# A change to a kernel

A Trainium2 kernel in raw Bass. Each change is traced through the code before it is run; then its result is given, and at the end why.

## The inputs

From the reference program:

~~~python
D_MODEL = 1024
BATCH = 1
SEQ = 128
DEPTH = 2
DEC_BATCH = 1
DEC_SEQ = 256
PAST_LEN = 128
GRID_W = 64
EPS = 1e-6
HEADS_A = 4
DK_A = 128
DV_A = 128
CONV_K = 5
CHUNK_A = 64
HEADS_B = 4
DK_B = 64
DV_B = 128
CHUNK_B = 64
HEADS_C = 8
KV_HEADS_C = 2
HEAD_DIM_C = 64
GROUP_C = HEADS_C // KV_HEADS_C
WINDOW = 128
Q_BLOCK = 128
ROPE_BASE = 10000.0
N_EXPERTS = 16
D_EXPERT = 512
EC_CAPACITY = 2
ADA_CHUNKS = 6
IN_SIZES = (
    HEADS_A * DK_A, HEADS_A * DK_A, HEADS_A * DV_A, HEADS_A * DV_A,
    HEADS_A, HEADS_A, HEADS_A, HEADS_A,
    HEADS_B * DK_B, HEADS_B * DK_B, HEADS_B * DV_B, HEADS_B * DV_B,
    HEADS_B, HEADS_B, HEADS_B, HEADS_B,
    HEADS_C * HEAD_DIM_C, KV_HEADS_C * HEAD_DIM_C, KV_HEADS_C * HEAD_DIM_C,
    D_MODEL, D_MODEL, D_MODEL,
)
N_IN = sum(IN_SIZES)
CONV_CH_A = 2 * HEADS_A * DK_A + HEADS_A * DV_A
kernel_name = "hybrid_diffusion_delta_mlstm_swa_ec_step"
~~~

The reference program's inputs, by name, type and shape:

~~~text
x_prompt: float32 [1, 128, 1024]
x_sample: float32 [1, 256, 1024]
cache_attn_k: float32 [1, 2, 128, 2, 64]
cache_attn_v: float32 [1, 2, 128, 2, 64]
state_delta: float32 [1, 2, 2, 4, 128, 128]
state_mlstm_c: float32 [1, 2, 2, 4, 64, 128]
state_mlstm_n: float32 [1, 2, 2, 4, 64]
state_mlstm_m: float32 [1, 2, 2, 4]
c: float32 [1, 1024]
c_ctx: float32 [1024]
ada_w: float32 [2, 1024, 6144]
ada_b: float32 [2, 6144]
norm1_g: float32 [2, 1024]
norm2_g: float32 [2, 1024]
w_in: float32 [2, 1024, 7456]
conv_qkv_a: float32 [2, 5, 1536]
delta_a_log: float32 [2, 2, 4]
delta_dt_bias: float32 [2, 2, 4]
delta_norm_g: float32 [2, 128]
mlstm_i_bias: float32 [2, 2, 4]
mlstm_f_bias: float32 [2, 2, 4]
mlstm_norm_g: float32 [2, 128]
attn_sink: float32 [2, 8]
w_branch_a: float32 [2, 512, 1024]
w_branch_b: float32 [2, 512, 1024]
w_branch_c: float32 [2, 512, 1024]
w_out: float32 [2, 1024, 1024]
w_router: float32 [2, 1024, 16]
w_expert_gate: float32 [2, 16, 1024, 512]
w_expert_up: float32 [2, 16, 1024, 512]
w_expert_down: float32 [2, 16, 512, 1024]
final_norm_g: float32 [1024]
~~~

## The kernel

This version passes the check below. Parts that the changes do not touch are left out, as marked.

~~~python
from contextlib import ExitStack
import concourse.bass as bass
from concourse import mybir
F32 = mybir.dt.float32
ALU = mybir.AluOpType
ACT = mybir.ActivationFunctionType
AX = mybir.AxisListType.X
D = 1024
KT = D // 128
SEQ, DSEQ, PAST = 128, 256, 128
N = SEQ + DSEQ
TILES = N // 128
GROUPS = ((0, 0, SEQ), (1, SEQ, N))
DEPTH = 2
EPS = 1e-6
H = 4
CH = 64
DKB, VA = 64, 132
CONV_K = 5
PADW = 2 + SEQ + 4 + DSEQ + 2
HC, DC = 8, 64
NE = 16
CAP_S, CAP_P = 2 * DSEQ // NE, 2 * SEQ // NE
ROWS = CAP_S + CAP_P
SLOT_E = 64
NEG = -1.0e30
ADA_BLOCKS = 6 * D // 512
C_QA, C_GATE_A, C_QB, C_VB, C_OB, C_GATE_B, C_QC, C_KC, C_G = 0, 2048, 2064, 2576, 3088, 3600, 3616, 4128, 4384
RING = 4
MIX_BLOCKS = 3 * 3 + 2
HEAD_BLOCKS = ADA_BLOCKS + 9
ADA_GROUPS = 3
PLAIN_BLOCKS = HEAD_BLOCKS + MIX_BLOCKS
LAYER_BLOCKS = PLAIN_BLOCKS + 3 * NE
Q_BLOCK = ADA_BLOCKS + 7 + 3
def loads_in_slot(last):
    return sum(8 if i == Q_BLOCK else 1 for i in range(last % RING, last + 1, RING))
E_UNROLL = 4
assert PLAIN_BLOCKS % RING == 0 and (3 * E_UNROLL) % RING == 0
BATCHES = ((0, 0, 0), (0, 1, 0), (1, 0, 1), (2, 0, 1), (2, 1, 1), (1, 1, 1))
NB = len(BATCHES)
LEVELS = (1, 2, 4, 8, 16, 32)
class Track:
    def __init__(self, sem, steps, base):
        self.sem, self.steps, self.made, self.base = sem, list(steps), 0, base
        self.per = len(self.steps)
        self.number = {s: i + 1 for i, s in enumerate(self.steps)}
        assert len(self.number) == self.per
    def at(self, l, step):
        return l * self.per + self.base + self.number[step]
    def before(self, l):
        return l * self.per + self.base
    def mark(self, step):
        assert self.steps[self.made % self.per] == step, (self.steps[self.made % self.per], step)
        self.made += 1
        return self.sem
    def looped(self, turns, body):
        self.made += (turns - 1) * body
# ... lines 59 to 100 left out
    where, cols, at = {}, [], 0
# ... lines 102 to 106 left out
def build_step(nc, args):
# ... lines 108 to 113 left out
    with ExitStack() as ctx:
        def sb(name, words):
            return ctx.enter_context(nc.sbuf_tensor(name, [128, words], F32))
        def sem(name):
            return ctx.enter_context(nc.semaphore(name))
        PS = ctx.enter_context(nc.psum_tensor("PS", [128, 8, 512], F32))
# ... lines 120 to 123 left out
        mod_b = sb("mod", 48 * 2)
# ... lines 125 to 130 left out
        ada_rows = sb("ada_rows", 512)
        small = sb("small", 1696)
        arena = sb("arena", 22304)
        xT = xT_b[:, :].rearrange("p (k n) -> p k n", k=KT)
        hT = hT_b[:, :].rearrange("p (k n) -> p k n", k=KT)
        mod = mod_b[:, :].rearrange("p (c v) -> p c v", v=2)
        def K(name):
            a, n = where[name]
            return const[:, a:a + n]
        def carve(base, at, *shape):
            n = 1
            for s in shape:
                n *= s
            assert at + n <= base.shape[1], (at, n)
            v = base[:, at:at + n]
            if len(shape) == 2:
                v = v.rearrange("p (a b) -> p a b", a=shape[0])
            if len(shape) == 3:
                v = v.rearrange("p (a b c) -> p a b c", a=shape[0], b=shape[1])
            if len(shape) == 4:
                v = v.rearrange("p (a b c d) -> p a b c d", a=shape[0], b=shape[1], c=shape[2])
            return v
        class Place:
            def __init__(self, base, at=0):
                self.base, self.at = base, at
            def __call__(self, *shape):
                n = 1
                for s in shape:
                    n *= s
                v = carve(self.base, self.at, *shape)
                self.at += n
                return v
        def over(ap, axis, n):
            shape = list(ap.shape)
            shape.insert(axis, n)
            return ap.unsqueeze(axis).broadcast_to(shape)
        P = Place(small)
# ... lines 168 to 206 left out
        A = Place(arena)
        yT = [A(H, N) for _ in range(3)]
        phase0 = A.at
        A = Place(arena, phase0)
        qkvT = A(3 * H, N)
        pads = A(4, PADW)
        acc = A(2, PADW - 4)
        states = A(2, 2, H, 128)
        S512 = [A(H, 128) for _ in range(15)]
        (G2, dec, dinc, dstr, vb, kbg, kd, Lm, LT, av, aT, X, XT, Wm, qd) = S512
        A = Place(arena, phase0 - 2 * H * N)
        Mb = [A(H, 128) for _ in range(5)]
        er = A(H, 128)
        uv, wT, vn, Sd = Mb[0:4]
        nrm = acc
        A = Place(arena, phase0)
        qkbT = A(4, N)
        kb_tok = A(TILES, 256)
        v_aug = A(TILES, H, VA)
# ... lines 226 to 233 left out
        A = Place(arena, phase0)
# ... lines 235 to 247 left out
        A = Place(arena, phase0 + KT * N)
# ... lines 249 to 251 left out
        A = Place(arena, 0)
# ... lines 253 to 263 left out
        A = Place(arena, e0 + NE // 2 * D)
# ... lines 265 to 271 left out
        rng = range
        steps = {
            "ring_used": [("block", i) for i in rng(LAYER_BLOCKS)],
            "pre_pe": ["rows", "x"], "pre_act": ["vec", "x"], "pre_dve": ["clear", "x"],
            "ada_pe": ["vec"] + [s for n in rng(3) for s in (("rows", n), ("tr", n))],
            "ada_act": ["vec", "rate"] + [("rows", n) for n in rng(3)], "ada_dve": [("mod", n) for n in rng(3)],
            "nrm_pe": ["ss0", "ss1"], "nrm_act": ["sq0", "sqrt0", "h0", "sq1", "sqrt1", "h1"],
            "nrm_dve": ["rstd0", "xn0", "rstd1", "xn1"],
            "gate_pe": ["proj", "cum"], "gate_act": ["exp", "ln", "ecum"], "gate_dve": ["biased", "lf", "args", "done"],
# ... lines 281 to 295 left out
               + [("s", b, 0), ("vn", b, 1)] + ([("vk", b + 1)] if b + 1 < NB else []) + [("s", b, 1)]
               + ([("qk", b + 1), ("la", b + 1)] if b + 1 < NB else [])],
            "delta_pool": [("m", b) for b in rng(NB)],
            "z_pe": [("z", j) for j in rng(4)] + ["ss"], "z_act": [("z", j) for j in rng(4)] + ["sq", "root"],
            "z_dve": ["root", ("y", 0)],
            "mp_pe": [("qk", j) for j in rng(4)] + [("kt", t) for t in rng(3)] + [("v", t) for t in rng(3)]
            + [("o", t) for t in rng(3)],
# ... lines 303 to 343 left out
        def base(name):
            return RING if name == "ring_used" else 7 if name.startswith("ex_") else 1
        T = {name: Track(sem(name), s, base(name)) for name, s in steps.items()}
# ... lines 347 to 354 left out
        final_stored = sem("final_stored")
        final_pe, final_act, final_dve = sem("final_pe"), sem("final_act"), sem("final_dve")
        apart = {e: sem(f"apart_{e}") for e in ("pe", "pool")}
        ADA_IN_BATCH = {1: 1, 3: 2}
        VEC_LOADS, STORES = 15, 13
        STATE_LOADS = 12
        def prime(eng, kind):
            for name in by_engine[kind]:
                eng.sem_inc(T[name].sem, base(name))
        done = {name: T[name].sem for name in T}
        def at(name, l, step):
            return T[name].at(l, step)
        def at_block(l, eg, i, back=0):
            return at("ring_used", l, ("block", i)) - 3 * back + eg * (3 * E_UNROLL)
        def at_expert(name, l, eg, step, back=0):
            per_expert = T[name].per // NE
            return at(name, l, step) - back * per_expert + eg * (E_UNROLL * per_expert)
        block = ctx.enter_context(nc.Block())
        @block.sync
        def _(sp):
            def load_block(l, i, src, e=None):
                sp.wait_ge(T["ring_used"].sem, l * LAYER_BLOCKS + 1 + i + (0 if e is None else e * 3))
                kt = src.shape[1]
                dst = ring[:, (i % RING) * KT * 512:(i % RING + 1) * KT * 512].rearrange("p (k n) -> p k n", k=kt)
                sp.dma_start(dst[:, :, 0:src.shape[2]], src).then_inc(slot_in[i % RING], 16)
            def rows(w, l, c0, c1):
                return w[ds(l, 1), :, c0:c1].rearrange("a (k p) n -> p (a k) n", p=128)
            sp.dma_start(const[:, :], consts).then_inc(start_in, 16)
# ... lines 383 to 389 left out
                def load_ada(i, n):
                    for b in range(4 * n, 4 * n + 4):
                        load_block(l, i + b % 4, rows(ada_w, l, 512 * b, 512 * b + 512))
                    return i + 4
                def load_merge(i, r, w):
                    load_block(l, i, rows(w, l, 0, D))
                    for h in range(2):
                        c0 = C_G + r * D + 512 * h
                        load_block(l, i + 1 + h, rows(w_in, l, c0, c0 + 512))
                    return i + 3
# ... lines 400 to 438 left out
                def load(dst, src, which=0, slow=False):
                    pool.sem_inc(apart["pool"], 1)
                    pool.dma_start(dst, src, allow_slow_non_contiguous=slow).then_inc((vec_in, state_in, stored)[which], 16)
                    count[which] += 1
                def bcast(dst, src):
                    load(dst, src.partition_broadcast(128) if len(src.shape) == 1 else src.broadcast_to([128] + list(src.shape[1:])))
# ... lines 445 to 511 left out
        def _(pe):
            mm = nc.tensor.matmul
            ident, ones = K("ident"), K("ones")
            def tr(out, in_, n=128):
                return nc.tensor.transpose(out, in_, ident[0:n, 0:n])
            def block_view(i, kt=KT):
                return ring[:, (i % RING) * KT * 512:(i % RING + 1) * KT * 512].rearrange("p (k n) -> p k n", k=kt)
            def landed(l, i, e=None):
                whole = loads_in_slot(LAYER_BLOCKS - RING + i % RING)
                pe.wait_ge(slot_in[i % RING], l * (16 * whole) + 16 * loads_in_slot(i)
                           + (0 if e is None else e * (48 // RING)))
            def used(i):
                return T["ring_used"].mark(("block", i))
            def channels(i, c, out):
                w = block_view(i)
                for k in range(KT):
                    ins = mm(out, w[:, k, 128 * c:128 * c + 128], hT[:, k, :], start=k == 0, stop=k == KT - 1)
                return ins
            def tokens(i, t, out, c0=0, c1=512):
                w = block_view(i)
                for k in range(KT):
                    ins = mm(out, hT[:, k, 128 * t:128 * t + 128], w[:, k, c0:c1], start=k == 0, stop=k == KT - 1)
                return ins
            def column_sums(l, which):
                pe.wait_ge(done["nrm_act"], at("nrm_act", l, f"sq{which}"))
                for k in range(KT):
                    ins = mm(PS[:, 5, 0:N], ones, norm_sq[:, k, :], start=k == 0, stop=k == KT - 1)
                ins.then_inc(T["nrm_pe"].mark(f"ss{which}"), 1)
            prime(pe, "pe")
            pe.wait_ge(start_in, 16 * 6)
            tr(PS[:, 7, 384:408], cond_rows[0:24, :], 24).then_inc(T["pre_pe"].mark("rows"), 1)
            pe.wait_ge(T["pre_act"].sem, T["pre_act"].at(0, "vec"))
            for k in range(KT):
                for t in range(TILES):
# ... lines 546 to 549 left out
            with pe.Fori(0, DEPTH) as l:
                blk = 0
                pe.wait_ge(vec_in, 16 * VEC_LOADS + l * (16 * VEC_LOADS))
                pe.wait_ge(T["cb_dve"].sem, T["cb_dve"].before(l))
                tr(PS[:, 6, 0:125], vec_row[0:125, :], 125).then_inc(T["ada_pe"].mark("vec"), 1)
                column_sums(l, 0)
                def ada_block(blk, n, bank, b):
                    landed(l, blk)
                    w = block_view(blk)
                    for k in range(KT):
                        for q in range(4):
                            ins = mm(PS[32 * q:32 * q + 2, bank, 128 * b:128 * b + 128], condT[:, 2 * k:2 * k + 2],
                                     w[:, k, 128 * q:128 * q + 128], start=k == 0, stop=k == KT - 1)
                    ins.then_inc(used(blk), 1)
                    if b == 3:
                        pe.drain().then_inc(T["ada_pe"].mark(("rows", n)), 1)
                    return blk + 1
                def ada_turn(n, bank):
                    pe.wait_ge(done["ada_act"], at("ada_act", l, ("rows", n)))
                    for b in range(4):
                        ins = tr(PS[:, bank, 128 * b:128 * b + 128], ada_rows[:, 128 * b:128 * b + 128])
                    ins.then_inc(T["ada_pe"].mark(("tr", n)), 1)
                for b in range(4):
                    blk = ada_block(blk, 0, 7, b)
                ada_turn(0, 7)
                pe.wait_ge(done["nrm_act"], at("nrm_act", l, "h0"))
                for t in range(TILES):
# ... lines 577 to 599 left out
                for j in range(8):
                    pe.wait_ge(done["conv_act"], at("conv_act", l, ("sq", j)))
                    mm(PS[:, j, 0:N], ones, (X if j % 2 else XT).rearrange("p h s -> p (h s)")[:, 0:N],
                       start=True, stop=True).then_inc(T["conv_pe"].mark(("ss", j)), 1)
                def heads_of(h):
                    return (2 * h, 2 * h + 1)
                def delta_row(b):
                    pe.wait_ge(done["delta_dve"], at("delta_dve", l, ("g2", b)))
                    mm(PS[:, 0, :], ones, G2.rearrange("p h s -> p (h s)"), start=True, stop=True)\
                        .then_inc(T["delta_pe"].mark(("row", b)), 1)
                def delta_tok(b):
                    t = BATCHES[b][0]
                    tok = slice(128 * t, 128 * t + 128)
                    for h in range(H):
                        tr(PS[:, 1, 128 * h:128 * h + 128], qkvT[:, 4 + h, tok])
                        ins = tr(PS[:, 2, 128 * h:128 * h + 128], qkvT[:, 8 + h, tok])
                    ins.then_inc(T["delta_pe"].mark(("tok", b)), 1)
                def delta_kk(b):
                    t = BATCHES[b][0]
                    tok = slice(128 * t, 128 * t + 128)
                    for h in range(H):
                        mm(PS[:, 3, 128 * h:128 * h + 128], qkvT[:, 4 + h, tok], qkvT[:, 4 + h, tok], start=True, stop=True)
                        ins = mm(PS[:, 4, 128 * h:128 * h + 128], qkvT[:, h, tok], qkvT[:, 4 + h, tok], start=True, stop=True)
                    ins.then_inc(T["delta_pe"].mark(("kk", b)), 1)
                pe.wait_ge(done["conv_dve"], at("conv_dve", l, ("unit", 7)))
                delta_row(0)
                delta_tok(0)
                delta_kk(0)
                for b, (t, d, g) in enumerate(BATCHES):
                    more = b + 1 < NB
                    pe.wait_ge(done["delta_dve"], at("delta_dve", l, ("la", b)))
                    for h in range(H):
                        ins = tr(PS[:, 5, 128 * h:128 * h + 128], Lm[:, h, :])
                    ins.then_inc(T["delta_pe"].mark(("lt", b)), 1)
                    pe.wait_ge(done["delta_pool"], at("delta_pool", l, ("m", b)))
                    for i in range(5):
                        for hf in range(2):
                            pe.wait_ge(done["delta_dve"], at("delta_dve", l, ("x0", b) if i == 0 else ("x", b, i - 1, hf)))
                            for n, h in enumerate(heads_of(hf)):
                                ins = mm(PS[:, 6 - hf, 128 * n:128 * n + 128], Mb[i][:, h, :], X[:, h, :], start=True, stop=True)
                            ins.then_inc(T["delta_pe"].mark(("w", b, i, hf)), 1)
                        if b in ADA_IN_BATCH and i < 4:
                            blk = ada_block(blk, ADA_IN_BATCH[b], 3, i)
                        for hf in range(2):
                            pe.wait_ge(done["delta_act"], at("delta_act", l, ("wc", b, i, hf)))
                            for n, h in enumerate(heads_of(hf)):
# ... lines 646 to 649 left out
                    for h in range(H):
                        ins = tr(PS[:, 5, 128 * h:128 * h + 128], av[:, h, :])
                    ins.then_inc(T["delta_pe"].mark(("at", b)), 1)
                    if b in ADA_IN_BATCH:
                        ada_turn(ADA_IN_BATCH[b], 3)
                    pe.wait_ge(done["delta_dve"], at("delta_dve", l, ("x", b, 4, 1)))
                    for h in range(H):
                        mm(PS[:, 1, 128 * h:128 * h + 128], XT[:, h, :], vb[:, h, :], start=True, stop=True)
                        ins = mm(PS[:, 2, 128 * h:128 * h + 128], kbg[:, h, :], XT[:, h, :], start=True, stop=True)
                    ins.then_inc(T["delta_pe"].mark(("uw", b)), 1)
                    pe.wait_ge(done["delta_act"], at("delta_act", l, ("wtc", b)))
                    pe.wait_ge(done["delta_dve"], at("delta_dve", l, ("u", b)))
                    if b == 2:
                        pe.wait_ge(state_in, 16 * 2 + l * (16 * STATE_LOADS))
                    for c in range(2):
                        cc = c if d == 0 else 1 - c
                        ch = slice(CH * cc, CH * cc + CH)
                        S = states[:, g, d]
                        if c:
                            pe.wait_ge(done["delta_dve"], at("delta_dve", l, ("s", b, 0)))
                        elif b:
                            pe.wait_ge(done["delta_dve"], at("delta_dve", l, ("s", b - 1, 1)))
                        for h in range(H):
                            ins = mm(PS[ch, 5, 128 * h:128 * h + 128], wT[:, h, ch], S[:, h, :], start=True, stop=True)
                        ins.then_inc(T["delta_pe"].mark(("ws", b, c)), 1)
                        if more and c == 0:
                            delta_row(b + 1)
                            delta_tok(b + 1)
                        if more and c == 1:
                            if b in ADA_IN_BATCH:
                                pe.wait_ge(done["ada_dve"], at("ada_dve", l, ("mod", ADA_IN_BATCH[b])))
                            delta_kk(b + 1)
                        pe.wait_ge(done["delta_dve"], at("delta_dve", l, ("vn", b, c)))
                        for h in range(H):
                            mm(PS[:, 6, CH * h:CH * h + CH], S[:, h, :], qd[:, h, ch], start=True, stop=False)
                            mm(PS[:, 6, CH * h:CH * h + CH], vn[ch, h, :], aT[ch, h, ch], start=False, stop=True)
                        for h in range(H):
                            ins = mm(PS[:, 7, 128 * h:128 * h + 128], kd[ch, h, :], vn[ch, h, :], start=True, stop=True)
                        ins.then_inc(T["delta_pe"].mark(("os", b, c)), 1)
                pe.wait_ge(done["delta_dve"], at("delta_dve", l, ("s", NB - 1, 1)))
                landed(l, blk)
                for j in range(4):
                    ins = channels(blk, j, PS[:, j, 0:N])
                    ins.then_inc(T["z_pe"].mark(("z", j)), 1)
                pe.drain().then_inc(used(blk), 1)
                blk += 1
                pe.wait_ge(done["z_act"], at("z_act", l, "sq"))
                for h in range(H):
                    ins = mm(PS[:, 4 + h, 0:N], ones, qkvT[:, 4 + h, :], start=True, stop=True)
                ins.then_inc(T["z_pe"].mark("ss"), 1)
                pe.wait_ge(done["z_dve"], at("z_dve", l, ("y", 0)))
                landed(l, blk)
                for j in range(4):
# ... lines 703 to 730 left out
                def gate_of_a(c):
                    if c % 4 == 0:
                        landed(l, merge_a + 1 + c // 4)
                    if c:
                        pe.wait_ge(done["ma_dve"], at("ma_dve", l, ("m", c - 1)))
                    channels(merge_a + 1 + c // 4, c % 4, PS[:, 7, 0:N]).then_inc(T["ma_pe"].mark(("g", c)), 1)
                def product_of_a(c):
                    if c == 0:
                        landed(l, merge_a)
                    pe.wait_ge(done["ma_act"], at("ma_act", l, ("sig", c)))
                    w = block_view(merge_a, 4)
                    for k in range(4):
                        ins = mm(PS[:, 7, 0:N], w[:, k, 128 * c:128 * c + 128], yT[0][:, k, :], start=k == 0, stop=k == 3)
                    ins.then_inc(T["ma_pe"].mark(("y", c)), 1)
                def mlstm_row(b):
                    pe.wait_ge(done["ml_dve"], at("ml_dve", l, ("g3", b)))
                    mm(PS[:, 0, :], ones, G3.rearrange("p h s -> p (h s)"), start=True, stop=True)\
                        .then_inc(T["ml_pe"].mark(("row", b)), 1)
                def mlstm_qk(b):
                    t, d, g = BATCHES[b]
                    if b:
                        pe.wait_ge(done["ml_dve"], at("ml_dve", l, ("c", b - 1, 1)))
                    for h in range(H):
                        q, j = h % 2, h // 2
                        rows_, tok = slice(64 * q, 64 * q + 64), slice(128 * t, 128 * t + 128)
                        ins = mm(PS[:, 1 + q, 128 * j:128 * j + 128], qkbT[rows_, j, tok], qkbT[rows_, 2 + j, tok],
                                 start=True, stop=True)
                    ins.then_inc(T["ml_pe"].mark(("qk", b)), 1)
# ... lines 759 to 848 left out
                def outputs_turned(t):
                    pe.wait_ge(done["at_dve"], at("at_dve", l, ("y", 2 * t + 1)))
                    for j in range(4):
                        ins = tr(PS[:, 7, 128 * j:128 * j + 128], yc_tok[:, 128 * j:128 * j + 128])
                    ins.then_inc(T["at_pe"].mark(("yt", t)), 1)
# ... lines 854 to 1013 left out
        def _(act):
            f = nc.scalar.activation
            flat = lambda v: v.rearrange("p h s -> p (h s)")
            def copy(out, in_):
                return f(out, in_, ACT.Copy)
            def ada_out(n, bank):
                act.wait_ge(done["ada_pe"], at("ada_pe", l, ("rows", n)))
                if n:
                    act.wait_ge(done["ada_pe"], at("ada_pe", l, ("tr", n - 1)))
                for q in range(4):
                    ins = copy(ada_rows[32 * q:32 * q + 2, :], PS[32 * q:32 * q + 2, bank, :])
                ins.then_inc(T["ada_act"].mark(("rows", n)), 1)
            def norm(l, which, sh, a):
                if which == 0:
                    act.wait_ge(T["cb_dve"].sem, T["cb_dve"].before(l))
                else:
                    act.wait_ge(done["mix_dve"], at("mix_dve", l, ("x", KT - 1)))
                    act.wait_ge(done["mix_pe"], at("mix_pe", l, ("o", KT - 1)))
                f(norm_sq, xT, ACT.Square).then_inc(T["nrm_act"].mark(f"sq{which}"), 1)
                act.wait_ge(done["nrm_pe"], at("nrm_pe", l, f"ss{which}"))
                f(rstd[:, :], PS[:, 5, 0:N], ACT.Sqrt, bias=EPS, scale=1.0 / D).then_inc(T["nrm_act"].mark(f"sqrt{which}"), 1)
                if which == 0:
                    ada_out(0, 7)
                act.wait_ge(done["nrm_dve"], at("nrm_dve", l, f"xn{which}"))
                act.wait_ge(done["ada_dve"], at("ada_dve", l, ("mod", which * 2)))
                for k in range(KT):
                    for g, a0, a1 in GROUPS:
                        n = 2 * (KT * which + k) + g
                        ins = f(hT[:, k, a0:a1], hT[:, k, a0:a1], ACT.Identity, bias=mod[:, sh + k, g:g + 1],
                                scale=affine[:, n:n + 1])
                ins.then_inc(T["nrm_act"].mark(f"h{which}"), 1)
            prime(act, "act")
            act.wait_ge(T["pre_pe"].sem, T["pre_pe"].at(0, "rows"))
            f(condT[:, :].rearrange("p (k v) -> p v k", v=2), PS[:, 7, 384:400].rearrange("p (v k) -> p v k", v=2), ACT.Silu)
            copy(fin_g[:, :], PS[:, 7, 400:408]).then_inc(T["pre_act"].mark("vec"), 1)
            act.wait_ge(T["pre_pe"].sem, T["pre_pe"].at(0, "x"))
            copy(xT[:, 0:4, :], PS[:, 0:4, 0:N]).then_inc(T["pre_act"].mark("x"), 1)
            act.wait_ge(T["pre_dve"].sem, T["pre_dve"].at(0, "x"))
            act.drain()
            with act.Fori(0, DEPTH) as l:
                act.wait_ge(done["ada_pe"], at("ada_pe", l, "vec"))
                copy(vecT[:, 0:125], PS[:, 6, 0:125]).then_inc(T["ada_act"].mark("vec"), 1)
                act.wait_ge(vec_in, 16 * VEC_LOADS + l * (16 * VEC_LOADS))
                f(neg_rate, a_log_b, ACT.Exp).then_inc(T["ada_act"].mark("rate"), 1)
                norm(l, 0, 0, 0)
                act.wait_ge(done["gate_dve"], at("gate_dve", l, "biased"))
# ... lines 1060 to 1068 left out
                for j in range(13):
                    if j < 12:
# ... lines 1071 to 1073 left out
                        copy(pads[:, j % 4, 2:2 + SEQ], PS[:, j % 4, 0:SEQ])
                        copy(pads[:, j % 4, 6 + SEQ:6 + N], PS[:, j % 4, SEQ:N]).then_inc(T["conv_act"].mark(("pad", j)), 1)
                    if j:
                        act.wait_ge(done["conv_dve"], at("conv_dve", l, ("conv", j - 1)))
# ... lines 1078 to 1081 left out
                for j in range(8):
                    if j >= 2:
                        act.wait_ge(done["conv_pe"], at("conv_pe", l, ("ss", j - 2)))
                    f((X if j % 2 else XT).rearrange("p h s -> p (h s)")[:, 0:N], qkvT[:, j, :], ACT.Square)\
                        .then_inc(T["conv_act"].mark(("sq", j)), 1)
                for j in range(8):
                    act.wait_ge(done["conv_pe"], at("conv_pe", l, ("ss", j)))
                    if j == 0:
                        act.wait_ge(done["conv_dve"], at("conv_dve", l, ("conv", 11)))
                    if j >= 2:
                        act.wait_ge(done["conv_dve"], at("conv_dve", l, ("unit", j - 2)))
                    s = 128.0 if j < 4 else 1.0
                    f(nrm[:, j % 2, 0:N], PS[:, j, 0:N], ACT.Sqrt, bias=EPS * s, scale=s).then_inc(T["conv_act"].mark(("root", j)), 1)
                def delta_decay(b):
                    act.wait_ge(done["delta_dve"], at("delta_dve", l, ("d", b)))
                    f(flat(er), PS[:, 0, :], ACT.Exp).then_inc(T["delta_act"].mark(("er", b)), 1)
                    f(flat(dec), flat(dec), ACT.Exp, scale=-1.0).then_inc(T["delta_act"].mark(("dec", b)), 1)
                delta_decay(0)
                for b in range(NB):
                    act.wait_ge(done["delta_pe"], at("delta_pe", l, ("lt", b)))
                    copy(flat(LT), PS[:, 5, :]).then_inc(T["delta_act"].mark(("ltc", b)), 1)
                    for i in range(5):
                        for hf in range(2):
                            act.wait_ge(done["delta_pe"], at("delta_pe", l, ("w", b, i, hf)))
                            copy(flat(Wm)[:, 256 * hf:256 * hf + 256], PS[:, 6 - hf, 0:256])\
                                .then_inc(T["delta_act"].mark(("wc", b, i, hf)), 1)
                    if b in ADA_IN_BATCH:
                        ada_out(ADA_IN_BATCH[b], 3)
                    act.wait_ge(done["delta_pe"], at("delta_pe", l, ("at", b)))
                    copy(flat(aT), PS[:, 5, :]).then_inc(T["delta_act"].mark(("atc", b)), 1)
                    act.wait_ge(done["delta_pe"], at("delta_pe", l, ("uw", b)))
                    copy(flat(wT), PS[:, 2, :]).then_inc(T["delta_act"].mark(("wtc", b)), 1)
                    if b + 1 < NB:
                        delta_decay(b + 1)
                for j in range(4):
                    act.wait_ge(done["z_pe"], at("z_pe", l, ("z", j)))
                    f(qkvT[:, j, :], PS[:, j, 0:N], ACT.Silu).then_inc(T["z_act"].mark(("z", j)), 1)
                f(qkvT[:, 4:8, :], yT[0], ACT.Square).then_inc(T["z_act"].mark("sq"), 1)
                act.wait_ge(done["z_pe"], at("z_pe", l, "ss"))
                f(qkvT[:, 4:8, :], PS[:, 4:8, 0:N], ACT.Sqrt, bias=EPS, scale=1.0 / 128).then_inc(T["z_act"].mark("root"), 1)
                for j in range(4):
                    act.wait_ge(done["mp_pe"], at("mp_pe", l, ("qk", j)))
# ... lines 1124 to 1128 left out
                def mlstm_exps(b):
                    act.wait_ge(done["ml_dve"], at("ml_dve", l, ("args", b)))
                    f(exps_b[:, b % 2], args_b, ACT.Exp).then_inc(T["ml_act"].mark(("ex", b)), 1)
                    f(flat(Em), flat(Em), ACT.Exp).then_inc(T["ml_act"].mark(("E", b)), 1)
                def gate_of_a(c):
                    act.wait_ge(done["ma_pe"], at("ma_pe", l, ("g", c)))
                    f(sig_a, PS[:, 7, 0:N], ACT.Sigmoid).then_inc(T["ma_act"].mark(("sig", c)), 1)
                mlstm_exps(0)
                gate_of_a(0)
                for b in range(NB):
                    act.wait_ge(done["ml_pe"], at("ml_pe", l, ("pt", b)))
                    copy(flat(PTm), PS[:, 2, :]).then_inc(T["ml_act"].mark(("ptc", b)), 1)
                    if b + 1 < NB:
                        mlstm_exps(b + 1)
                    gate_of_a(b + 1)
                gate_of_a(KT - 1)
                act.wait_ge(done["ml_dve"], at("ml_dve", l, "ss"))
                f(stab[:, 0:12], stab[:, 0:12], ACT.Sqrt, bias=EPS, scale=1.0 / 128).then_inc(T["ml_act"].mark("root"), 1)
                for t in range(TILES):
                    act.wait_ge(done["ml_pe"], at("ml_pe", l, ("yt", t)))
# ... lines 1149 to 1153 left out
                act.wait_ge(done["ap_pe"], at("ap_pe", l, "k"))
                copy(kcT, PS[:, 4, 0:N]).then_inc(T["ap_act"].mark("k"), 1)
                act.wait_ge(done["ap_pe"], at("ap_pe", l, "ckT"))
                copy(ckT, PS[:, 0, 0:PAST]).then_inc(T["ap_act"].mark("ckT"), 1)
                def exponentials(u):
                    keys = SEQ if u // 2 == 0 else PAST + DSEQ
                    act.wait_ge(done["at_dve"], at("at_dve", l, ("mx", u)))
                    for j in range(4):
                        f(prob[:, u % 2, j, 0:keys], prob[:, u % 2, j, 0:keys], ACT.Exp, bias=nmax[:, u % 2, j:j + 1],
                          accum_out=sums[:, u % 2, j:j + 1])
                    f(esink[:, u % 2, :], esink[:, u % 2, :], ACT.Exp).then_inc(T["at_act"].mark(("e", u)), 1)
                def outputs_turned(t):
                    act.wait_ge(done["at_pe"], at("at_pe", l, ("yt", t)))
                    copy(yT[2][:, :, 128 * t:128 * t + 128], PS[:, 7, :].rearrange("p (j s) -> p j s", j=4))\
                        .then_inc(T["at_act"].mark(("yt", t)), 1)
# ... lines 1169 to 1218 left out
        def _(v):
            V = nc.vector
            TT, TS, STT, RED = V.tensor_tensor, V.tensor_scalar, V.scalar_tensor_tensor, V.tensor_reduce
            flat = lambda a: a.rearrange("p h s -> p (h s)")
            def heads(bank):
                return PS[:, bank, :].rearrange("p (h s) -> p h s", h=H)
            def norm(l, which):
                v.wait_ge(done["nrm_act"], at("nrm_act", l, f"sqrt{which}"))
                V.reciprocal(rstd[:, :], rstd[:, :]).then_inc(T["nrm_dve"].mark(f"rstd{which}"), 1)
                v.drain()
                TT(hT, xT, over(rstd[:, :], 1, KT), ALU.mult).then_inc(T["nrm_dve"].mark(f"xn{which}"), 1)
# ... lines 1230 to 1236 left out
            with v.Fori(0, DEPTH) as l:
                V.memset(pads, 0.0)
                norm(l, 0)
                def ada_mod(n, bank):
                    v.wait_ge(done["ada_pe"], at("ada_pe", l, ("tr", n)))
                    out = mod[:, 16 * n:16 * n + 16, :].rearrange("p (b q) v -> p b q v", q=4)
                    src = PS[:, bank, :].rearrange("p (b q r) -> p b q r", b=4, q=4)[:, :, :, 0:2]
                    for g in range(2):
                        ins = TT(out[:, :, :, g], src[:, :, :, g],
                                 vecT[:, 16 * n:16 * n + 16].rearrange("p (b q) -> p b q", q=4), ALU.add)
                    if n == 1:
                        ins.then_inc(T["ada_dve"].mark(("mod", n)), 1)
                        return
                    v.drain()
                    m = n // 2
                    STT(affine[:, 16 * m:16 * m + 16].rearrange("p (k v) -> p k v", v=2),
                        mod[:, 24 * m + 8:24 * m + 16, :], 1.0, over(vecT[:, 48 + 8 * m:56 + 8 * m], 2, 2),
                        ALU.add, ALU.mult).then_inc(T["ada_dve"].mark(("mod", n)), 1)
# ... lines 1255 to 1305 left out
                D_ = T["delta_dve"]
                def delta_g2(b):
                    t, d, g = BATCHES[b]
                    TT(G2, over(K(f"tri{d}"), 1, H), over(g_lf[:, t, d, 0:H], 2, 128), ALU.mult).then_inc(D_.mark(("g2", b)), 1)
                def delta_d(b):
                    t, d, g = BATCHES[b]
                    v.wait_ge(done["delta_pe"], at("delta_pe", l, ("row", b)))
                    for h in range(H):
                        ins = TS(dec[:, h, :], PS[:, 0, 128 * h:128 * h + 128], cum[:, t, d, h:h + 1], 0.0, ALU.subtract, ALU.max)
                    ins.then_inc(D_.mark(("d", b)), 1)
                def delta_vk(b):
                    t, d, g = BATCHES[b]
                    v.wait_ge(done["delta_pe"], at("delta_pe", l, ("tok", b)))
                    TT(vb, heads(2), over(beta[:, t, 4 * d:4 * d + 4], 2, 128), ALU.mult)
                    TT(kbg, heads(1), over(kbg_f[:, t, d, :], 2, 128), ALU.mult).then_inc(D_.mark(("vk", b)), 1)
# ... lines 1321 to 1341 left out
                for b, (t, d, g) in enumerate(BATCHES):
# ... lines 1343 to 1357 left out
                            TT(XT[:, two], XT[:, two], y[:, 1], ALU.subtract).then_inc(D_.mark(("x", b, i, hf)), 1)
                    v.wait_ge(done["delta_pe"], at("delta_pe", l, ("uw", b)))
                    V.tensor_copy(flat(uv), PS[:, 1, :]).then_inc(D_.mark(("u", b)), 1)
                    if b in ADA_IN_BATCH:
                        ada_mod(ADA_IN_BATCH[b], 3)
                    if more:
                        delta_g2(b + 1)
                    v.drain()
                    if b == 2:
                        v.wait_ge(state_in, 16 * 2 + l * (16 * STATE_LOADS))
                    for c in range(2):
                        cc = c if d == 0 else 1 - c
                        ch = slice(CH * cc, CH * cc + CH)
                        S = states[:, g, d]
# ... lines 1372 to 1387 left out
                    if more:
                        delta_la(b + 1)
                v.wait_ge(done["z_act"], at("z_act", l, "root"))
                V.reciprocal(qkvT[:, 4:8, :], qkvT[:, 4:8, :]).then_inc(T["z_dve"].mark("root"), 1)
                TS(yT[0], yT[0], vecT[:, 124:125], None, ALU.mult)
                v.drain()
                TT(yT[0], yT[0], qkvT[:, 4:8, :], ALU.mult)
                v.drain()
                TT(yT[0], yT[0], qkvT[:, 0:4, :], ALU.mult).then_inc(T["z_dve"].mark(("y", 0)), 1)
                v.drain()
                V.memset(v_aug[:, :, :, 128:129], 1.0)
                V.memset(m_state[:, 0], 0.0)
# ... lines 1400 to 1409 left out
                D_ = T["ml_dve"]
                def gate_rows(b):
                    t, d, g = BATCHES[b]
                    TT(G3, over(K("ident"), 1, H), over(gates[:, t, 16 + 4 * d:20 + 4 * d], 2, 128), ALU.mult)
                    TT(g3b, over(K(f"tri{d}"), 1, H), over(g_lf[:, t, d, H:2 * H], 2, 128), ALU.mult)
                    v.drain()
                    TT(G3, G3, g3b, ALU.subtract).then_inc(D_.mark(("g3", b)), 1)
# ... lines 1417 to 1452 left out
                def product_of_a(c):
                    v.wait_ge(done["ma_pe"], at("ma_pe", l, ("y", c)))
                    v.wait_ge(done["ma_act"], at("ma_act", l, ("sig", c)))
                    TT(mixT[:, c, :], PS[:, 7, 0:N], sig_a, ALU.mult).then_inc(T["ma_dve"].mark(("m", c)), 1)
                gate_rows(0)
                front(0)
                for b, (t, d, g) in enumerate(BATCHES):
# ... lines 1460 to 1478 left out
                    for c in range(2):
                        v.wait_ge(done["ml_pe"], at("ml_pe", l, ("up", b, c)))
                        C_ = Cst[:, g, d, :, 0:129]
# ... lines 1482 to 1611 left out
                for t in range(TILES):
# ... lines 1613 to 1615 left out
                    R = PS[:, 0:4, :].rearrange("p n (e s) -> p (n e) s", s=128)
# ... lines 1617 to 1682 left out
_INS = ["x_prompt", "x_sample", "cache_attn_k", "cache_attn_v", "state_delta", "state_mlstm_c", "state_mlstm_n",
# ... lines 1684 to 1687 left out
_OUTS = [(1, SEQ, D), (1, DSEQ, D), (1, DEPTH, SEQ, 2, DC), (1, DEPTH, SEQ, 2, DC), (1, DEPTH, 2, H, 128, 128),
         (1, DEPTH, 2, H, DKB, 128), (1, DEPTH, 2, H, DKB), (1, DEPTH, 2, H)]
def kernel(**inputs):
# ... lines 1691 to 1696 left out
    for name in _INS:
        a = _np.ascontiguousarray(inputs[name])
        arrays[f"in_{name}_dram"] = a
        args.append(nc.dram_tensor(f"in_{name}_dram", a.shape, _mybir.dt.from_np(a.dtype), kind="ExternalInput").ap())
    a = const_columns()[0]
    arrays["in_consts_dram"] = a
    args.append(nc.dram_tensor("in_consts_dram", a.shape, F32, kind="ExternalInput").ap())
    for i, shape in enumerate(_OUTS):
        args.append(nc.dram_tensor(f"out_{i}_dram", shape, F32, kind="ExternalOutput").ap())
# ... lines 1706 to 1709 left out
~~~

## The check

Each version is built for the chip and then run in the instruction-level simulator with its race detector on. The run must end, and the outputs must be finite and agree with the reference within bounds. A version can fail by a data race, a semaphore race, a deadlock, NaN or inf, wrong values, a read of memory that it has not written, or a refusal by the build. The simulator fills memory that was never written with NaN and refuses most reads of bytes that still belong to an earlier tile.

## Change 1, to the kernel above

~~~diff
--- before.py
+++ after.py
@@ -209,6 +209,7 @@
         phase0 = A.at
         A = Place(arena, phase0)
         qkvT = A(3 * H, N)
+        pads_at = arena[:, A.at:A.at + 4 * PADW]
         pads = A(4, PADW)
         acc = A(2, PADW - 4)
         states = A(2, 2, H, 128)
@@ -219,6 +220,7 @@
         er = A(H, 128)
         uv, wT, vn, Sd = Mb[0:4]
         nrm = acc
+        silu_z = carve(pads_at, 0, H, N)
         A = Place(arena, phase0)
         qkbT = A(4, N)
         kb_tok = A(TILES, 256)
@@ -273,8 +275,8 @@
         steps = {
             "ring_used": [("block", i) for i in rng(LAYER_BLOCKS)],
             "pre_pe": ["rows", "x"], "pre_act": ["vec", "x"], "pre_dve": ["clear", "x"],
-            "ada_pe": ["vec"] + [s for n in rng(3) for s in (("rows", n), ("tr", n))],
-            "ada_act": ["vec", "rate"] + [("rows", n) for n in rng(3)], "ada_dve": [("mod", n) for n in rng(3)],
+            "ada_pe": ["vec"] + [s for n in rng(3) for s in [("rows", n, b) for b in rng(4)] + [("tr", n)]],
+            "ada_act": ["vec", "rate"] + [("rows", n, b) for n in rng(3) for b in rng(4)], "ada_dve": [("mod", n) for n in rng(3)],
             "nrm_pe": ["ss0", "ss1"], "nrm_act": ["sq0", "sqrt0", "h0", "sq1", "sqrt1", "h1"],
             "nrm_dve": ["rstd0", "xn0", "rstd1", "xn1"],
             "gate_pe": ["proj", "cum"], "gate_act": ["exp", "ln", "ecum"], "gate_dve": ["biased", "lf", "args", "done"],
@@ -296,7 +298,7 @@
                + [("s", b, 0), ("vn", b, 1)] + ([("vk", b + 1)] if b + 1 < NB else []) + [("s", b, 1)]
                + ([("qk", b + 1), ("la", b + 1)] if b + 1 < NB else [])],
             "delta_pool": [("m", b) for b in rng(NB)],
-            "z_pe": [("z", j) for j in rng(4)] + ["ss"], "z_act": [("z", j) for j in rng(4)] + ["sq", "root"],
+            "z_pe": [("z", j) for j in (0, 1, 2, 3)] + ["ss"], "z_act": [("z", j) for j in (0, 1, 2, 3)] + ["sq", "root"],
             "z_dve": ["root", ("y", 0)],
             "mp_pe": [("qk", j) for j in rng(4)] + [("kt", t) for t in rng(3)] + [("v", t) for t in rng(3)]
             + [("o", t) for t in rng(3)],
@@ -355,7 +357,10 @@
         final_stored = sem("final_stored")
         final_pe, final_act, final_dve = sem("final_pe"), sem("final_act"), sem("final_dve")
         apart = {e: sem(f"apart_{e}") for e in ("pe", "pool")}
-        ADA_IN_BATCH = {1: 1, 3: 2}
+        EARLY_ADA = {1: (1, 1), 2: (1, 3), 3: (2, 1), 4: (2, 3)}
+        LATE_ADA = {0: (1, 0), 1: (1, 2), 2: (2, 0), 3: (2, 2)}
+        EARLY_Z, LATE_Z = {5: 1}, {4: 0, 5: 2}
+        ADA_TURN = {2: 1, 4: 2}
         VEC_LOADS, STORES = 15, 13
         STATE_LOADS = 12
         def prime(eng, kind):
@@ -561,11 +566,10 @@
                             ins = mm(PS[32 * q:32 * q + 2, bank, 128 * b:128 * b + 128], condT[:, 2 * k:2 * k + 2],
                                      w[:, k, 128 * q:128 * q + 128], start=k == 0, stop=k == KT - 1)
                     ins.then_inc(used(blk), 1)
-                    if b == 3:
-                        pe.drain().then_inc(T["ada_pe"].mark(("rows", n)), 1)
+                    pe.drain().then_inc(T["ada_pe"].mark(("rows", n, b)), 1)
                     return blk + 1
                 def ada_turn(n, bank):
-                    pe.wait_ge(done["ada_act"], at("ada_act", l, ("rows", n)))
+                    pe.wait_ge(done["ada_act"], at("ada_act", l, ("rows", n, 3)))
                     for b in range(4):
                         ins = tr(PS[:, bank, 128 * b:128 * b + 128], ada_rows[:, 128 * b:128 * b + 128])
                     ins.then_inc(T["ada_pe"].mark(("tr", n)), 1)
@@ -621,16 +625,31 @@
                         mm(PS[:, 3, 128 * h:128 * h + 128], qkvT[:, 4 + h, tok], qkvT[:, 4 + h, tok], start=True, stop=True)
                         ins = mm(PS[:, 4, 128 * h:128 * h + 128], qkvT[:, h, tok], qkvT[:, 4 + h, tok], start=True, stop=True)
                     ins.then_inc(T["delta_pe"].mark(("kk", b)), 1)
+                def z_channels(j, bank):
+                    landed(l, blk)
+                    channels(blk, j, PS[:, bank, 0:N]).then_inc(T["z_pe"].mark(("z", j)), 1)
                 pe.wait_ge(done["conv_dve"], at("conv_dve", l, ("unit", 7)))
                 delta_row(0)
                 delta_tok(0)
                 delta_kk(0)
                 for b, (t, d, g) in enumerate(BATCHES):
                     more = b + 1 < NB
+                    if b in EARLY_ADA:
+                        blk = ada_block(blk, EARLY_ADA[b][0], 5, EARLY_ADA[b][1])
+                        pe.wait_ge(done["ada_act"], at("ada_act", l, ("rows", *EARLY_ADA[b])))
+                    if b in EARLY_Z:
+                        z_channels(EARLY_Z[b], 5)
+                        pe.wait_ge(done["z_act"], at("z_act", l, ("z", EARLY_Z[b])))
                     pe.wait_ge(done["delta_dve"], at("delta_dve", l, ("la", b)))
                     for h in range(H):
                         ins = tr(PS[:, 5, 128 * h:128 * h + 128], Lm[:, h, :])
                     ins.then_inc(T["delta_pe"].mark(("lt", b)), 1)
+                    if b in ADA_TURN:
+                        ada_turn(ADA_TURN[b], 4)
+                    if b in LATE_ADA:
+                        blk = ada_block(blk, LATE_ADA[b][0], 3, LATE_ADA[b][1])
+                    if b in LATE_Z:
+                        z_channels(LATE_Z[b], 3)
                     pe.wait_ge(done["delta_pool"], at("delta_pool", l, ("m", b)))
                     for i in range(5):
                         for hf in range(2):
@@ -638,8 +657,6 @@
                             for n, h in enumerate(heads_of(hf)):
                                 ins = mm(PS[:, 6 - hf, 128 * n:128 * n + 128], Mb[i][:, h, :], X[:, h, :], start=True, stop=True)
                             ins.then_inc(T["delta_pe"].mark(("w", b, i, hf)), 1)
-                        if b in ADA_IN_BATCH and i < 4:
-                            blk = ada_block(blk, ADA_IN_BATCH[b], 3, i)
                         for hf in range(2):
                             pe.wait_ge(done["delta_act"], at("delta_act", l, ("wc", b, i, hf)))
                             for n, h in enumerate(heads_of(hf)):
@@ -650,8 +667,6 @@
                     for h in range(H):
                         ins = tr(PS[:, 5, 128 * h:128 * h + 128], av[:, h, :])
                     ins.then_inc(T["delta_pe"].mark(("at", b)), 1)
-                    if b in ADA_IN_BATCH:
-                        ada_turn(ADA_IN_BATCH[b], 3)
                     pe.wait_ge(done["delta_dve"], at("delta_dve", l, ("x", b, 4, 1)))
                     for h in range(H):
                         mm(PS[:, 1, 128 * h:128 * h + 128], XT[:, h, :], vb[:, h, :], start=True, stop=True)
@@ -676,8 +691,12 @@
                             delta_row(b + 1)
                             delta_tok(b + 1)
                         if more and c == 1:
-                            if b in ADA_IN_BATCH:
-                                pe.wait_ge(done["ada_dve"], at("ada_dve", l, ("mod", ADA_IN_BATCH[b])))
+                            if b in LATE_ADA:
+                                pe.wait_ge(done["ada_act"], at("ada_act", l, ("rows", *LATE_ADA[b])))
+                            if b in LATE_Z:
+                                pe.wait_ge(done["z_act"], at("z_act", l, ("z", LATE_Z[b])))
+                            if b in ADA_TURN:
+                                pe.wait_ge(done["ada_dve"], at("ada_dve", l, ("mod", ADA_TURN[b])))
                             delta_kk(b + 1)
                         pe.wait_ge(done["delta_dve"], at("delta_dve", l, ("vn", b, c)))
                         for h in range(H):
@@ -686,11 +705,7 @@
                         for h in range(H):
                             ins = mm(PS[:, 7, 128 * h:128 * h + 128], kd[ch, h, :], vn[ch, h, :], start=True, stop=True)
                         ins.then_inc(T["delta_pe"].mark(("os", b, c)), 1)
-                pe.wait_ge(done["delta_dve"], at("delta_dve", l, ("s", NB - 1, 1)))
-                landed(l, blk)
-                for j in range(4):
-                    ins = channels(blk, j, PS[:, j, 0:N])
-                    ins.then_inc(T["z_pe"].mark(("z", j)), 1)
+                z_channels(3, 4)
                 pe.drain().then_inc(used(blk), 1)
                 blk += 1
                 pe.wait_ge(done["z_act"], at("z_act", l, "sq"))
@@ -1016,13 +1031,14 @@
             flat = lambda v: v.rearrange("p h s -> p (h s)")
             def copy(out, in_):
                 return f(out, in_, ACT.Copy)
-            def ada_out(n, bank):
-                act.wait_ge(done["ada_pe"], at("ada_pe", l, ("rows", n)))
-                if n:
+            def ada_out(n, b, bank):
+                act.wait_ge(done["ada_pe"], at("ada_pe", l, ("rows", n, b)))
+                if n and b == 0:
                     act.wait_ge(done["ada_pe"], at("ada_pe", l, ("tr", n - 1)))
                 for q in range(4):
-                    ins = copy(ada_rows[32 * q:32 * q + 2, :], PS[32 * q:32 * q + 2, bank, :])
-                ins.then_inc(T["ada_act"].mark(("rows", n)), 1)
+                    ins = copy(ada_rows[32 * q:32 * q + 2, 128 * b:128 * b + 128],
+                               PS[32 * q:32 * q + 2, bank, 128 * b:128 * b + 128])
+                ins.then_inc(T["ada_act"].mark(("rows", n, b)), 1)
             def norm(l, which, sh, a):
                 if which == 0:
                     act.wait_ge(T["cb_dve"].sem, T["cb_dve"].before(l))
@@ -1033,7 +1049,8 @@
                 act.wait_ge(done["nrm_pe"], at("nrm_pe", l, f"ss{which}"))
                 f(rstd[:, :], PS[:, 5, 0:N], ACT.Sqrt, bias=EPS, scale=1.0 / D).then_inc(T["nrm_act"].mark(f"sqrt{which}"), 1)
                 if which == 0:
-                    ada_out(0, 7)
+                    for b in range(4):
+                        ada_out(0, b, 7)
                 act.wait_ge(done["nrm_dve"], at("nrm_dve", l, f"xn{which}"))
                 act.wait_ge(done["ada_dve"], at("ada_dve", l, ("mod", which * 2)))
                 for k in range(KT):
@@ -1096,26 +1113,34 @@
                     act.wait_ge(done["delta_dve"], at("delta_dve", l, ("d", b)))
                     f(flat(er), PS[:, 0, :], ACT.Exp).then_inc(T["delta_act"].mark(("er", b)), 1)
                     f(flat(dec), flat(dec), ACT.Exp, scale=-1.0).then_inc(T["delta_act"].mark(("dec", b)), 1)
+                def z_out(j, bank):
+                    act.wait_ge(done["z_pe"], at("z_pe", l, ("z", j)))
+                    f(silu_z[:, j, :], PS[:, bank, 0:N], ACT.Silu).then_inc(T["z_act"].mark(("z", j)), 1)
                 delta_decay(0)
                 for b in range(NB):
+                    if b in EARLY_ADA:
+                        ada_out(*EARLY_ADA[b], 5)
+                    if b in EARLY_Z:
+                        z_out(EARLY_Z[b], 5)
                     act.wait_ge(done["delta_pe"], at("delta_pe", l, ("lt", b)))
                     copy(flat(LT), PS[:, 5, :]).then_inc(T["delta_act"].mark(("ltc", b)), 1)
+                    if b in LATE_ADA:
+                        ada_out(*LATE_ADA[b], 3)
+                    if b in LATE_Z:
+                        z_out(LATE_Z[b], 3)
                     for i in range(5):
                         for hf in range(2):
                             act.wait_ge(done["delta_pe"], at("delta_pe", l, ("w", b, i, hf)))
                             copy(flat(Wm)[:, 256 * hf:256 * hf + 256], PS[:, 6 - hf, 0:256])\
                                 .then_inc(T["delta_act"].mark(("wc", b, i, hf)), 1)
-                    if b in ADA_IN_BATCH:
-                        ada_out(ADA_IN_BATCH[b], 3)
                     act.wait_ge(done["delta_pe"], at("delta_pe", l, ("at", b)))
                     copy(flat(aT), PS[:, 5, :]).then_inc(T["delta_act"].mark(("atc", b)), 1)
                     act.wait_ge(done["delta_pe"], at("delta_pe", l, ("uw", b)))
                     copy(flat(wT), PS[:, 2, :]).then_inc(T["delta_act"].mark(("wtc", b)), 1)
                     if b + 1 < NB:
                         delta_decay(b + 1)
-                for j in range(4):
-                    act.wait_ge(done["z_pe"], at("z_pe", l, ("z", j)))
-                    f(qkvT[:, j, :], PS[:, j, 0:N], ACT.Silu).then_inc(T["z_act"].mark(("z", j)), 1)
+                z_out(3, 4)
+                act.wait_ge(done["delta_dve"], at("delta_dve", l, ("s", NB - 1, 1)))
                 f(qkvT[:, 4:8, :], yT[0], ACT.Square).then_inc(T["z_act"].mark("sq"), 1)
                 act.wait_ge(done["z_pe"], at("z_pe", l, "ss"))
                 f(qkvT[:, 4:8, :], PS[:, 4:8, 0:N], ACT.Sqrt, bias=EPS, scale=1.0 / 128).then_inc(T["z_act"].mark("root"), 1)
@@ -1358,8 +1383,8 @@
                             TT(XT[:, two], XT[:, two], y[:, 1], ALU.subtract).then_inc(D_.mark(("x", b, i, hf)), 1)
                     v.wait_ge(done["delta_pe"], at("delta_pe", l, ("uw", b)))
                     V.tensor_copy(flat(uv), PS[:, 1, :]).then_inc(D_.mark(("u", b)), 1)
-                    if b in ADA_IN_BATCH:
-                        ada_mod(ADA_IN_BATCH[b], 3)
+                    if b in ADA_TURN:
+                        ada_mod(ADA_TURN[b], 4)
                     if more:
                         delta_g2(b + 1)
                     v.drain()
@@ -1393,7 +1418,7 @@
                 v.drain()
                 TT(yT[0], yT[0], qkvT[:, 4:8, :], ALU.mult)
                 v.drain()
-                TT(yT[0], yT[0], qkvT[:, 0:4, :], ALU.mult).then_inc(T["z_dve"].mark(("y", 0)), 1)
+                TT(yT[0], yT[0], silu_z, ALU.mult).then_inc(T["z_dve"].mark(("y", 0)), 1)
                 v.drain()
                 V.memset(v_aug[:, :, :, 128:129], 1.0)
                 V.memset(m_state[:, 0], 0.0)
~~~

### Trace

1. Hunks in order.
- `pads_at`, `silu_z`: a [H, N] view over the `pads` words of `arena`.
- `steps`: `ada_pe` and `ada_act` get one ("rows", n, b) per block; the `z_pe` and `z_act` lists are unchanged in content.
- `ADA_IN_BATCH` gives way to EARLY_ADA, LATE_ADA, EARLY_Z, LATE_Z, ADA_TURN.
- PE `ada_block` drains and marks after every block; `ada_turn` waits for ("rows", n, 3).
- PE delta loop: `z_channels`; early work into bank 5 before "lt"; turn into bank 4 and late work into bank 3 after "lt"; new waits before `delta_kk(b + 1)`.
- PE tail: the wait on `delta_dve` ("s", NB-1, 1) is removed; `z_channels(3, 4)` replaces four channels.
- ACT: `ada_out` per block, `z_out` into `silu_z`, the removed wait reappears before "sq".
- DVE: `ada_mod` reads bank 4; the last product reads `silu_z`.

2. Space and legality. PADW = 2+128+4+256+2 = 392, so `pads` holds 1568 words and `silu_z` needs 4×384 = 1536. It fits and stays clear of `acc`. ACT reads PSUM and writes SBUF in fp32, which is legal. ACT writes j = 0, 1, 2, 3 before the DVE read, which follows ("root"), marked after them. The first write, in batch 4, follows waits on `delta_pe` that descend from ("unit", 7), so the convolution is done with `pads`. The next layer clears them again with `V.memset(pads, 0.0)`.

3. Do the marks match the lists? PE issues ada blocks as b0 late (1,0); b1 early (1,1), late (1,2); b2 early (1,3), turn 1, late (2,0); b3 early (2,1), late (2,2); b4 early (2,3), turn 2. That is the `ada_pe` list order. ACT copies in the same order. z runs 0 (b4 late), 1 (b5 early), 2 (b5 late), 3 (tail) on both engines. `ada_dve` marks mod 1 at b2 and mod 2 at b4. No assert in `Track.mark` fires.

4. Ring and cycles. `blk` advances over the same eight ada blocks in the same order and reaches the z block at b4 early, before `z_channels(0, 3)`. `used(blk)` for it follows the final drain. The early wait has PE at the start of b+1 waiting for ACT `ada_out`, which sits behind `delta_decay(b + 1)`. That needs ("d", b+1), which needs ("row", b+1), issued by PE in c = 0 of batch b. Nothing there depends on later PE work. ACT's late `ada_out` follows "ltc" and waits for a block that PE issues straight after "lt". No cycle appears in the printed lines.

5. `ada_rows`. Turn 1 at b2 waits for ACT ("rows", 1, 3). ACT's (2,0) copy waits ("tr", 1), and (2,1) to (2,3) follow it on the same queue. The (1,0) copy waits ("tr", 0). Reads and overwrites are fenced both ways.

6. Group 0 in bank 7. Before the change ACT read bank 7 once, after ("rows", 0), marked when all four blocks had drained. Now `ada_out(0, 0, 7)` waits only for ("rows", 0, 0) and reads `PS[32q:32q+2, 7, 0:128]`. PE runs `for b in range(4): blk = ada_block(blk, 0, 7, b)` with no wait on `ada_act` between blocks. Block 1 writes `PS[32q:32q+2, 7, 128:256]`: same bank, same quadrants q = 0 to 3. Does an earlier ACT wait cover it? ACT waited "ss0", which `column_sums(l, 0)` marks before any ada block, and "vec". Neither covers blocks 1 to 3. The same holds for copy b=1 against blocks 2 and 3, and b=2 against block 3. The columns differ, but the Trainium skill, "PSUM — Partial Sum Buffer", states that two engines on one bank × quadrant collide even at different addresses and must be guarded by bank × quadrant. Nothing orders this TensorE write against the ScalarE read, on any schedule: a bank conflict at the start of layer 0.

7. Bank 5, early block at b = 1. PE writes `PS[32q:32q+2, 5, 128:256]` with no wait except `landed`. The previous contents are "ws" of batch 0, c = 1, read by DVE for ("vn", 0, 1), which PE waited for. ACT's "atc" read precedes "wtc", also waited for. Bank 5 also receives the hf = 1 "w" products; their readers finish before ("x", b, 4, 1). "lt" then waits for ACT's copy. Closed on the printed waits; any DVE read of bank 5 after "vn" lies in lines left out.

8. Banks 3 and 4 after "lt". `delta_kk(b)` fills both. The late block overwrites bank 3, and the turn overwrites bank 4, after the wait for ("la", b). Both readers appear complete at ("la", b), though `delta_la` is left out. Lines 646 to 649, the matmuls of each level i, are also left out, so their banks are unknown. Before `delta_kk(b + 1)` PE waits for ACT's late rows, late z and ("mod", n), which closes the refill of banks 3 and 4.

9. The removed tail wait. `z_channels(3, 4)` writes bank 4 after ("os", 5, 1); the last printed reader is the ("qk", 5) step, earlier than ("vn", 5, 1). The "ss" matmuls into banks 4 to 7 wait for "sq", which now follows ACT's wait on ("s", 5, 1), so DVE's reads of banks 6 and 7 are done. Bank 4 is read by `z_out(3, 4)` just before; "sq" completes behind it on ScalarE's FIFO queue. `qkvT[:, 4:8]` is overwritten by "sq" only after ("s", 5, 1), later than every `delta_kk` and `delta_tok`. This chain holds.

10. Partial banks. In the early and late paths ACT reads only the 128 columns and two partitions just written with `start=k == 0`, each q in its own quadrant. `ada_mod` reads bank 4 after a full transpose. No unwritten read arises and the values are unchanged.

11. Weighing. The delta-loop moves are fenced as far as the printed lines show, with residual risk in the unseen banks of step 8, which would also be a race. The one fault certain from printed lines is step 6, met before the delta loop of layer 0. A pass is possible only if the race detector judges by bytes alone, since columns are disjoint. The check lists a PSUM bank conflict as a race, so the forecast is a data race between the bank 7 ada matmuls and ACT's per-block copies.

Verdict before the run: it fails with a data race (chance of passing: 22 in 100).

### Result

The version failed with a data race.

~~~text
PsumBankConflict: PSUM bank conflict (core 0): Activation READ(PS) and the earlier PE WRITE(PS) both use PSUM bank 7, partitions 0-31, and nothing orders them: the earlier instruction is PE instruction #71 and engine Activation is only synchronized with PE instructions through #66.
Prior Instruction I-933 :  PE Matmult out=[dt.float32@PS_set+3712:[[4096, 2], [1, 128]]] in=[dt.float32@ring_set+4608:[[16384, 128], [1, 128]], dt.float32@condT_set+2:[[16, 128], [1, 2]]] start_tensor_calc=False stop_tensor_calc=False tile_size=(128, 32) tile_position=(0, 0) 
Current Instruction I-4807 : ACT Activation wait:S[ada_pe]>=R[Activation_tmp_4804] out=[dt.float32@ada_rows_set:[[512, 2], [1, 128]]] in=[dt.float32@PS_set+3584:[[4096, 2], [1, 128]], 0, 1, 0] func=ActivationFunctionType.Copy 
~~~

## Trying a fix

Step 6 found this: PE #71 writes PS_set+3712, block 1's columns in bank 7, while Activation reads PS_set+3584, block 0's, synchronized only through #66. Group 0's copies must start after ("rows", 0, 3); one ScalarE wait supplies that. Banks 3 and 5 receive single blocks.

~~~diff
--- before.py
+++ after.py
@@ -1050,4 +1050,5 @@
                 f(rstd[:, :], PS[:, 5, 0:N], ACT.Sqrt, bias=EPS, scale=1.0 / D).then_inc(T["nrm_act"].mark(f"sqrt{which}"), 1)
                 if which == 0:
+                    act.wait_ge(done["ada_pe"], at("ada_pe", l, ("rows", 0, 3)))
                     for b in range(4):
                         ada_out(0, b, 7)
~~~

The wait puts all four bank 7 block writes before the first copy, and `ada_turn` already waits for the last copy. PE needs no ScalarE step between these blocks, so no cycle or new count arises. The remaining risk is what the early stop hid: left-out level matmuls in banks 3 or 4, or a left-out early load into the words that `silu_z` now keeps alive. A pass is somewhat more likely than not. Chance of passing: 66 in 100.

The patched version passed the check.

The run confirms that the wait removes the reported conflict and shows no second fault that the check can find; the patched version was not run on a chip. It cures the fault and gives up overlap between group 0's copies and its later blocks. The delta-loop moves stay. "must start after ("rows", 0, 3)" is too strong: a PE wait on `ada_act` between blocks would also do. The forecast's remaining risks were guesses at left-out lines.

## Why change 1 failed

The deciding rule comes from the Trainium skill, "PSUM — Partial Sum Buffer": two engines must be kept apart by bank × quadrant, not by address. In the original kernel `if b == 3:` made ACT wait until all four blocks had drained, so no block was still being written when a copy read the bank.

A chip would be harmed whenever the two overlap: that page reports a collision error and mostly wrong read data (not run).

The trace in hindsight. Step 6 decided it. Four details are misstated, and none changes the verdict. Step 11 says that the check lists a PSUM bank conflict as a race; the printed check names a data race but no bank conflict, and only the result shows that the conflict counts as one. Step 9 calls ("qk", 5) the last printed reader of bank 4, but that step reads bank 1 and not bank 4; the last reader of bank 4 is the ("la", 5) step, and the code of neither is printed. Step 4 says that the late block comes straight after "lt"; in batch 2 `ada_turn(1, 4)` stands between them, and its wait for ("rows", 1, 3) is already met. Step 10's 128 columns and two partitions hold for the ada copies only; `z_out` reads 128 partitions and 384 columns, all written by `channels`.

Steps 7, 8 and 9 rested partly on left-out lines: DVE reads of bank 5 after "vn", `delta_la`, and the banks of the unseen level matmuls. Step 2 also relied on the unseen convolution lines for the last read of `pads`. The patched version keeps all of those moves unchanged and passes, so in the simulator those doubts close. The first result also settles step 11's doubt: for two engines in PSUM the detector judges by bank and partitions, not by bytes alone.

To carry over. When a wait for a whole group of matmuls is split into one wait per block, check whether the reader of block b shares a PSUM bank and quadrant with the blocks that PE is still writing; disjoint columns do not separate them.
